# A change to a kernel

A Trainium2 kernel in Tile. Each change is traced through the code before it is run; then its result is given, and at the end why.

## The inputs

From the reference program:

~~~python
D_MODEL = 1024
BATCH = 1
SEQ = 2048
DEPTH = 1
CTX_LEN = 256
GRID_W = 64
D_MIX = 2 * D_MODEL
W_BR = D_MIX // 4
NORM_EPS = 1e-6
HY_ORDER = 2
HY_EMB = 33
HY_BANDS = (HY_EMB - 1) // 2
HY_HID = 64
HY_SHORT = 3
HY_TARGET = 1e-2
HY_MIN_DECAY = math.log(HY_TARGET) / 1.5
HY_MAX_DECAY = math.log(HY_TARGET) / 0.3
HY_EPS = 1e-6
RG_HEADS = 8
RG_HD = W_BR // RG_HEADS
RG_C = 8.0
RG_CONV = 4
HG_DK = 128
HG_HEADS = W_BR // HG_DK
HG_CHUNK = 64
M2_HD = 64
M2_HEADS = W_BR // M2_HD
M2_GROUPS = 2
M2_STATE = 128
M2_CONV = 4
M2_CHUNK = 64
M2_XBC = W_BR + 2 * M2_GROUPS * M2_STATE
PIECES = (3 * W_BR, W_BR, W_BR, W_BR, W_BR, W_BR, W_BR, W_BR, W_BR, M2_XBC, M2_HEADS, W_BR)
IN_COLS = sum(PIECES)
SPLIT_IDX = tuple(int(v) for v in np.cumsum(PIECES)[:-1])
kernel_name = 'hybrid_hyena_rglru_hgrn2_ssd_prefix'
_first_inputs = setup_inputs
_narrow_inputs = setup_inputs
~~~

The reference program's inputs, by name, type and shape:

~~~text
x: float32 [1, 2048, 1024]
c: float32 [1, 1024]
ctx: float32 [1, 256, 1024]
c_ctx: float32 [1024]
w_mod: float32 [1, 1024, 3072]
b_mod: float32 [1, 3072]
norm_w: float32 [1, 1024]
w_in: float32 [1, 1024, 7176]
w_out: float32 [1, 2048, 1024]
hy_conv_w: float32 [1, 3, 1536]
hy_conv_b: float32 [1, 1536]
hy_w1: float32 [1, 33, 64]
hy_b1: float32 [1, 64]
hy_w2: float32 [1, 64, 64]
hy_b2: float32 [1, 64]
hy_w3: float32 [1, 64, 2048]
hy_freq: float32 [1, 64]
hy_skip: float32 [1, 2, 512]
rg_conv_w: float32 [1, 2, 4, 512]
rg_conv_b: float32 [1, 2, 512]
rg_wa: float32 [1, 2, 8, 64, 64]
rg_ba: float32 [1, 2, 512]
rg_wx: float32 [1, 2, 8, 64, 64]
rg_bx: float32 [1, 2, 512]
rg_lam: float32 [1, 2, 512]
hg_lb: float32 [1, 2, 512]
hg_norm_w: float32 [1, 512]
m2_conv_w: float32 [1, 2, 4, 1024]
m2_conv_b: float32 [1, 2, 1024]
m2_dt_bias: float32 [1, 2, 8]
m2_a_log: float32 [1, 2, 8]
m2_d: float32 [1, 2, 8]
m2_norm_w: float32 [1, 512]
final_norm_w: float32 [1024]
~~~

## The kernel

This version passes the check below. Parts that the changes do not touch are left out, as marked.

~~~python
import math
from contextlib import ExitStack
from itertools import chain
import numpy as np
import concourse.bass as bass
import concourse.tile as tile
from concourse import mybir
from concourse._compat import with_exitstack
F32 = mybir.dt.float32
F32R = mybir.dt.float32r
I32 = mybir.dt.int32
BF16 = mybir.dt.bfloat16
AF = mybir.ActivationFunctionType
ALU = mybir.AluOpType
AX = mybir.AxisListType
PSUM = bass.MemoryType.PSUM
DRAM = bass.MemoryType.DRAM
D = 1024
KD = D // 128
NL = 2048
NC = 256
NT = NC + NL
W = 512
CH = 128
EPS = 1e-6
C_HY, C_GHY, C_RG, C_GRG, C_Q, C_FF, C_FB, C_V, C_GHG, C_XBC, C_DT, C_GM2 = (
    0, 1536, 2048, 2560, 3072, 3584, 4096, 4608, 5120, 5632, 6656, 6664)
def _layout():
    rows = {}
    n = 0
    for name, r in (
        ("c", 8), ("c_ctx", 8), ("b_mod", 24), ("norm_w", 8),
        ("hy_conv_w", 36), ("hy_conv_b", 12),
        ("rg_conv_w", 32), ("rg_conv_b", 8), ("rg_ba", 8), ("rg_bx", 8), ("rg_lam", 8),
        ("m2_conv_w", 64), ("m2_conv_b", 16), ("hg_lb", 8), ("hy_skip", 8),
    ):
        rows[name] = (n, r)
        n += r
    return rows, n
PROWS, NPROWS = _layout()
NPT = (NPROWS + 127) // 128
def host_constants():
    f = np.float32
    n = NL
    t = np.linspace(0.0, 1.0, n, dtype=f)[:, None]
    bands = np.linspace(1e-4, 15, 16, dtype=f)[None]
    ang = f(2.0 * math.pi / n) * np.arange(n, dtype=f)[:, None] * bands
    emb = np.concatenate([t, np.cos(ang), -np.sin(ang)], axis=-1).T
    zt = np.zeros((2, 64, n // 2))
    zt[:, :33] = emb.reshape(33, 2, n // 2).transpose(1, 0, 2)
    lo, hi = math.log(1e-2) / 1.5, math.log(1e-2) / 0.3
    deltas = np.abs(np.linspace(lo, hi, W, dtype=f))
    win = np.exp(-t * deltas).T
    win = np.concatenate([win, np.zeros((W, 1))], axis=1)
    n2 = np.arange(128)[:, None, None]
    k1 = np.arange(17)[None, :, None]
    k2 = np.arange(128)[None, None, :]
    ph = 2.0 * math.pi * ((n2 * (k1 + 32 * k2)) % 4096) / 4096.0
    ec, es = np.cos(ph), np.sin(ph)
    ef = np.stack([ec, es, -es], axis=2)
    eg = np.stack([ec, es - ec, -es - ec], axis=2)
    for k in (0, 16):
        eg[:, k] = np.stack([0.0 * ec[:, k], ec[:, k], -es[:, k]], axis=1)
    wk = np.where((np.arange(17) == 0) | (np.arange(17) == 16), 1.0, 2.0)[None, :, None] / 4096.0
    ict, ist = np.transpose(ec, (2, 1, 0)) * wk, np.transpose(es, (2, 1, 0)) * wk
    ei = np.stack([ict, ist, -ist], axis=2)
    d1 = np.zeros((8, 16, 32, 8))
    dk = np.zeros((4, 32, 32, 4))
    d2 = np.zeros((32, 4, 4, 16))
    n1 = np.arange(16)
    for j in range(32):
# ... lines 72 to 83 left out
    gt = (s[:, None] > s[None, :])
    lvl = np.zeros((2, 4, 32, 6, 32))
    u = np.arange(32)
    lvl[:, :, :, 0, :] = np.eye(32)
# ... lines 88 to 94 left out
    return {
        "k_zt": g(zt.reshape(128, n // 2)), "k_win": g(win),
        "k_ef": g(ef), "k_eg": g(eg), "k_ei": g(ei),
        "k_d1": g(d1.reshape(128, 256)), "k_d2": g(d2.reshape(128, 64)),
        "k_dk": g(dk.reshape(128, 128)),
        "k_tri": g(np.stack([ident, le, gt, le.T, gt.T], axis=1)),
        "k_t64": g(np.stack([le & near, gt & near, le.T & near, gt.T & near], axis=1)),
        "k_lvl": g(lvl.reshape(2, 128, 6 * 32).transpose(1, 0, 2)),
    }
def weave(*streams, stop=False):
    live = [[g, 0.0, total] for g, total in streams]
    while live:
        s = min(live, key=lambda t: t[1] / t[2])
        cost = next(s[0], None)
        if cost is not None:
            s[1] += max(cost, 1e-3)
            continue
        if stop and s[0] is streams[0][0]:
            return
        live.remove(s)
# ... lines 115 to 128 left out
def pipelined(streams):
    live = []
    for s in chain(streams, [None] * 8):
        live = ([s] if s is not None else []) + live
        kept = []
        for g in live:
            c = next(g, None)
            if c is not None:
                kept.append(g)
                yield c
        live = kept
def run(*streams):
    for g in streams:
        for _ in g:
            pass
class Kern:
    def __init__(self, ctx, tc, a):
        self.ctx, self.tc, self.nc, self.a = ctx, tc, tc.nc, a
        self.const = self.pool(ctx, "const")
        self.mid = None
        self.dr = ctx.enter_context(tc.tile_pool(name="dr", bufs=1, space=DRAM))
        self.pmap, self.turn, self.ready = {}, {}, {}
        self.silu = True
        self.evac = self.nc.scalar.copy
    def pool(self, e, name, bufs=1, side="left"):
        return e.enter_context(self.tc.tile_pool(name=name, bufs=bufs, side=side, reuse_waits="tile"))
    def banks(self, e, name, side, tags, more=False, **names):
        p = e.enter_context(self.tc.tile_pool(name=name, bufs=1, space=PSUM, side=side, reuse_waits="tile"))
        for n, t in chain(((t, t) for t in tags), names.items()):
            old = self.pmap.get(n, [])
            self.pmap[n] = [(p, t, tags[t])] * tags[t] + (old if more else [])
            if more:
                e.callback(self.pmap.__setitem__, n, old)
    def pst(self, name):
        slots = self.pmap[name]
        self.turn[name] = i = self.turn.get(name, -1) + 1
        p, tag, n = slots[i % len(slots)]
        return p.tile([128, 512], F32, tag=tag, name=name, bufs=n)
    def dt(self, name, shape):
        return self.dr.tile(list(shape), F32, tag=name, name=name)
    def mm(self, out, lhsT, rhs, start, stop):
        self.nc.tensor.matmul(out=out, lhsT=lhsT, rhs=rhs, start=start, stop=stop)
    def mm3(self, out, l, r, first, last):
        (lh, ll), (rh, rl) = l, r
        self.mm(out, lh, rh, first, False)
        self.mm(out, lh, rl, False, False)
        self.mm(out, ll, rh, False, last)
    def tr(self, out, in_):
        self.nc.tensor.transpose(out=out, in_=in_, identity=self.ident)
    def params(self):
        nc, a, const = self.nc, self.a, self.const
        tri = const.tile([128, 5, 128], F32, name="tri")
        nc.sync.dma_start(out=tri, in_=a["k_tri"])
        self.ident = tri[:, 0, :]
        self.tri = tri
        lvl = self.mid.tile([128, 2, 6, 32], F32, name="lvl")
        nc.sync.dma_start(out=lvl, in_=a["k_lvl"].rearrange("p d (l t) -> p d l t", l=6))
        self.lvl = lvl
        ones = const.tile([128, 128], F32, name="ones")
        nc.vector.memset(ones, 1.0)
        self.ones = ones
        cols = const.tile([128, NPT * 128], F32, name="cols")
        with ExitStack() as e:
            p = self.pool(e, "prm")
            for i in range(NPT):
                r = min(128, NPROWS - i * 128)
                t = p.tile([128, 128], F32, name=f"prow{i}")
                nc.sync.dma_start(out=t[:r], in_=a["params"][i * 128:i * 128 + r])
                q = self.pst("prt")
                nc.tensor.transpose(out=q[:, :r], in_=t[:r], identity=self.ident[:r, :r])
                nc.scalar.copy(out=cols[:, i * 128:i * 128 + r], in_=q[:, :r])
        self.cols = cols
        self.epsb = const.tile([128, 1], F32, name="epsb")
        nc.vector.memset(self.epsb, EPS)
    def col(self, name, i=0, n=None):
        o, r = PROWS[name]
        return self.cols[:, o + i:o + i + (n or 1)]
    def bcast_rows(self, dst, src, n):
        for o in range(0, n, 512):
            m = min(512, n - o)
            q = self.pst("bc")
            self.mm(q[:, :m], self.ones[0:1, :], src[0:1, o:o + m], True, True)
            self.nc.scalar.copy(out=dst[:, o:o + m], in_=q[:, :m])
    def rstd(self, out, ss, inv_n, pool, w, tag):
        nc = self.nc
        v = pool.tile([128, w], F32, tag=f"{tag}v", name=f"{tag}v")
        r = pool.tile([128, w], F32, tag=f"{tag}r", name=f"{tag}r")
        t = pool.tile([128, w], F32, tag=f"{tag}t", name=f"{tag}t")
        nc.vector.tensor_scalar(out=v, in0=ss, scalar1=inv_n, scalar2=EPS, op0=ALU.mult, op1=ALU.add)
        nc.scalar.activation(out=r, in_=v, func=AF.Sqrt)
        nc.vector.reciprocal(out=r, in_=r)
        nc.vector.tensor_tensor(out=t, in0=r, in1=r, op=ALU.mult)
        nc.vector.tensor_tensor(out=t, in0=t, in1=v, op=ALU.mult)
        nc.vector.tensor_scalar(out=t, in0=t, scalar1=-0.5, scalar2=1.5, op0=ALU.mult, op1=ALU.add)
        nc.vector.tensor_tensor(out=out, in0=r, in1=t, op=ALU.mult)
    def modulation(self, p):
        nc, a, const = self.nc, self.a, self.const
        self.sc = const.tile([128, 8, 2], F32, name="sc")
        self.sh = const.tile([128, 8, 2], F32, name="sh")
        self.gb = const.tile([128, D], F32, name="gb")
        cond = p.tile([128, 8, 32], F32, name="cond")
        nc.vector.memset(cond, 0.0)
        o, _ = PROWS["c"]
        sg = p.tile([128, 16], F32, name="csg")
        nc.scalar.activation(out=sg, in_=self.cols[:, o:o + 16], func=AF.Silu)
        nc.vector.tensor_copy(out=cond[:, :, 0:2], in_=sg.rearrange("p (s k) -> p k s", s=2))
        brow = p.tile([1, D], F32, name="brow")
        nc.sync.dma_start(out=brow, in_=a["b_mod"][0:1, 2 * D:3 * D])
        cols = p.tile([128, 32], F32, name="mcol")
        self.sel = p.tile([128, 1], F32, name="msel")
        nc.vector.tensor_reduce(
            out=self.sel, in_=self.ident.rearrange("p (k s) -> p k s", s=32)[:, :, 0:1].rearrange("p k s -> p (k s)"),
            op=ALU.add, axis=AX.X)
        for j in range(24):
            wt = p.tile([128, 8, 128], F32, tag="wm", name="wm", bufs=4)
# ... lines 244 to 248 left out
            r = p.tile([128, 128], F32, tag="mrow", name="mrow", bufs=2)
            nc.scalar.copy(out=r, in_=q[:, :128])
            if j < 16:
                t = q[:, 128:256]
                self.tr(t, r)
                tv = t.rearrange("p (k s) -> p s k", s=32)[:, 0:2]
                nc.vector.tensor_reduce(out=cols[:, 2 * j:2 * j + 2], in_=tv, op=ALU.add, axis=AX.X)
            else:
                c = slice((j - 16) * 128, (j - 15) * 128)
# ... lines 258 to 270 left out
    def h_tiles(self, n, pool, name):
        return [pool.tile([128, 8, n], F32R, tag=f"{w}{n}", name=f"{w}{name}", bufs=1) for w in ("hi", "lo")]
    def load_h(self, h, src, t0, n, s, xp):
        nc = self.nc
        hi, lo = h
        for u in range(0, n, 256):
            xt = [xp.tile([128, D], F32, tag="x", name="x", bufs=4) for i in range(2)]
            ss = xp.tile([128, 4], F32, tag="ss", name="ss", bufs=2)
            rs = xp.tile([128, 2], F32, tag="rs", name="rs", bufs=2)
            for i in range(2):
                nc.sync.dma_start(out=xt[i], in_=src[t0 + u + i * 128:t0 + u + (i + 1) * 128, :])
                for c in range(2):
                    sq = xp.tile([128, 2, 256], F32, tag="h", name="sq", bufs=2)
# ... lines 284 to 291 left out
            for k in range(0, 8, 2):
                q = self.pst("xT")
                t = xp.tile([128, 2, 256], F32, tag="h", name="h", bufs=2)
# ... lines 295 to 303 left out
                eng.tensor_tensor(
                    out=lo[:, k:k + 2, u:u + 256], in0=t, in1=hi[:, k:k + 2, u:u + 256], op=ALU.subtract)
                yield 0.44
    def spill(self):
        d = self.dt
        self.HY = [d(f"HY{i}", [W, NL]) for i in range(3)]
        self.G1 = d("G1", [128, 4, NL])
        self.U2 = d("U2", [128, 4, NT])
        self.G3 = d("G3", [128, 4, NL])
        self.Q = d("Q", [128, 4, NT])
        self.Z = [d("ZF", [128, 4, NT]), d("ZB", [128, 4, NT])]
        self.V = d("V", [NT, W])
        self.G8 = d("G8", [NL, W])
        self.X9 = d("X9", [128, 8, NT])
        self.DT = d("DT", [NT, 8])
        self.G11 = d("G11", [NL, W])
    def weights(self, c0, n, wp):
        nc = self.nc
        if c0 in self.ready:
            return self.ready.pop(c0)
        raw = wp.tile([128, 8, 260], F32, tag="wraw", name="wraw", bufs=1)
        nc.sync.dma_start(
            out=raw[:, :, :n], in_=self.a["w_in"][0, :, c0:c0 + n].rearrange("(k p) c -> p k c", p=128))
        hi = wp.tile([128, 8, 260], F32R, tag="whi", name="whi")
        lo = wp.tile([128, 8, 260], F32R, tag="wlo", name="wlo")
        self.evac(out=hi[:, :, :n], in_=raw[:, :, :n])
        nc.gpsimd.tensor_tensor(out=lo[:, :, :n], in0=raw[:, :, :n], in1=hi[:, :, :n], op=ALU.subtract)
        return hi, lo
    def gate(self, out, q):
        nc = self.nc
        if self.silu:
            nc.scalar.activation(out=out, in_=q, func=AF.Silu)
            return
        nc.scalar.activation(out=out, in_=q, func=AF.Sigmoid)
        nc.vector.tensor_tensor(out=out, in0=out, in1=q, op=ALU.mult)
    def conv_cm(self, c0, j):
        nc = self.nc
        def emit(w, block):
            (hi, lo), u0, n = block
            wh, wl = w
            t0 = u0 - NC
            first, last = t0 == 0, t0 + n == NL
            for r in (j, j + 1):
                q = self.pst("pq")
# ... lines 348 to 352 left out
                u = self.yp.tile([128, n + 4], F32, tag="hu", name="hu")
# ... lines 354 to 363 left out
                y = self.yp.tile([128, n + 4], F32, tag="hv", name="hv")[:, a:b]
                cw = lambda t: self.hcw[:, t, r:r + 1]
                nc.scalar.activation(out=y, in_=u[:, a + 1:b + 1], func=AF.Identity, scale=cw(1), bias=cw(3))
                for t in (0, 2):
# ... lines 368 to 371 left out
                    z = self.yp.tile([128, n + 4], F32, tag="hz", name="hz")[:, a:b]
# ... lines 373 to 375 left out
                if r >= 8:
                    g = self.yp.tile([128, n + 4], F32, tag="hg", name="hg")[:, a:b]
# ... lines 378 to 382 left out
    def cm(self, c0, j, dst, ep, gate=False, ctx=True, base=0):
        nc = self.nc
        def emit(w, block):
            (hi, lo), u0, n = block
            wh, wl = w
            for e in range(2):
# ... lines 389 to 394 left out
                st = ep.tile([128, 512], F32, tag="st", name="st")
# ... lines 396 to 403 left out
        def emit(w, block):
            (hi, lo), u0, nt = block
            wh, wl = w
            for i in range(nt // 128):
                q = self.pst("pt")
                t = slice(i * 128, (i + 1) * 128)
                for k in range(8):
                    self.mm3(q[:, :n], (hi[:, k, t], lo[:, k, t]), (wh[:, k, :n], wl[:, k, :n]), k == 0, k == 7)
                    if k < 7:
                        yield 0.33
                put(u0 + i * 128, q)
                yield 0.33
# ... lines 416 to 442 left out
    def cost(tasks, blocks):
        return sum(10.4 * b[2] / 512 for t in tasks for b in blocks if t[2] or b[1] >= NC)
    def columns(self, ep):
        nc = self.nc
        def put_v(o):
            def f(u, q):
                st = ep.tile([128, 260], F32, tag="sv", name="sv")
                self.evac(out=st[:, :256], in_=q[:, :256])
                nc.sync.dma_start(out=self.V[u:u + 128, o:o + 256], in_=st[:, :256])
            return f
        def put_gate(dst, wrow, o):
            def f(u, q):
                st = ep.tile([128, 260], F32, tag="sv", name="sv")
                self.gate(st[:, :256], q[:, :256])
                nc.gpsimd.tensor_tensor(out=st[:, :256], in0=st[:, :256], in1=wrow[:, o:o + 256], op=ALU.mult)
                nc.sync.dma_start(out=dst[u - NC:u - NC + 128, o:o + 256], in_=st[:, :256])
            return f
        def put_dg(u, q):
            st = ep.tile([128, 260], F32, tag="sv", name="sv")
            nc.scalar.copy(out=st[:, 0:8], in_=q[:, 0:8])
            nc.sync.dma_start(out=self.DT[u:u + 128, :], in_=st[:, 0:8])
            if u >= NC:
                self.gate(st[:, 8:260], q[:, 8:260])
                nc.sync.dma_start(out=self.G11[u - NC:u - NC + 128, 0:252], in_=st[:, 8:260])
        def put_g2(u, q):
            st = ep.tile([128, 260], F32, tag="sv", name="sv")
            self.gate(st, q[:, :260])
            nc.sync.dma_start(out=self.G11[u - NC:u - NC + 128, 252:512], in_=st)
# ... lines 471 to 484 left out
    def row(self, t, ap, name):
        n = t.shape[1]
        with ExitStack() as e_:
            p = self.pool(e_, f"row{name}")
            r = p.tile([1, n], F32, name=f"r{name}")
            self.nc.sync.dma_start(out=r, in_=ap)
            self.bcast_rows(t, r, n)
    def hy_mlp(self, hold, window):
        nc, a, tc = self.nc, self.a, self.tc
        self.hs = [hold.tile([128, NL], F32R, name=f"hs{i}") for i in range(2)]
        self.w3h = hold.tile([128, 4 * W], F32R, name="w3h")
        self.w3l = hold.tile([64, 4 * W], F32R, name="w3l")
        with ExitStack() as e_:
            p = self.pool(e_, "fl", side="right")
            zt = p.tile([128, NL // 2], F32, name="zt")
            nc.sync.dma_start(out=zt, in_=a["k_zt"])
            ws = p.tile([128, 259], F32, name="mlp")
            nc.sync.dma_start(out=ws, in_=a["mlp"])
            w1, w2, bf = ws[:, 0:128], ws[:, 128:256], ws[:, 256:259]
            w3 = p.tile([128, 4 * W], F32, name="w3")
            for e in range(2):
                nc.sync.dma_start(out=w3[e * 64:(e + 1) * 64, :], in_=a["hy_w3"][0])
            window(0)
            nc.gpsimd.tensor_copy(out=self.w3h, in_=w3)
            fb = p.tile([128, 2], F32, name="fb")
            nc.vector.tensor_scalar(out=fb, in0=bf[:, 0:2], scalar1=bf[:, 2:3], scalar2=None, op0=ALU.mult)
            nc.gpsimd.tensor_tensor(out=self.w3l, in0=w3[:64], in1=self.w3h[:64], op=ALU.subtract)
            h = p.tile([128, NL // 2], F32, name="h1")
            for layer in range(2):
                for b in range(2):
                    s = slice(b * 512, (b + 1) * 512)
                    q = self.pst("fq")
                    self.mm(q, *((w2, h[:, s]) if layer else (w1, zt[:, s])), True, True)
                    x = p.tile([128, 512], F32, tag="fx", name="fx", bufs=2)
                    kk = p.tile([128, 512], F32, tag="fk", name="fk", bufs=2)
                    nc.scalar.activation(
                        out=x, in_=q, func=AF.Identity, scale=bf[:, 2:3], bias=fb[:, layer:layer + 1])
                    if layer == 0:
                        self.sin(h[:, s], x, kk)
                        continue
                    o = x
                    self.sin(o, x, kk)
                    hi = p.tile([128, 512], F32R, tag="fh", name="fh", bufs=2)
                    lo = p.tile([128, 512], F32R, tag="fg", name="fg", bufs=2)
                    nc.scalar.copy(out=hi, in_=o)
                    nc.vector.tensor_tensor(out=lo, in0=o, in1=hi, op=ALU.subtract)
                    for e in range(2):
                        r = slice(e * 64, (e + 1) * 64)
                        c = slice(e * 1024 + b * 512, e * 1024 + (b + 1) * 512)
                        nc.scalar.copy(out=self.hs[0][0:64, c], in_=hi[r])
                        nc.vector.tensor_copy(out=self.hs[0][64:128, c], in_=lo[r])
            nc.gpsimd.tensor_copy(out=self.hs[1][:, 0:1], in_=self.hs[0][:, 0:1])
            nc.gpsimd.tensor_copy(out=self.hs[1][:, 1:1024], in_=self.hs[0][:, NL - 1:1024:-1])
            nc.vector.tensor_copy(out=self.hs[1][:, 1024:], in_=self.hs[0][:, 1024:0:-1])
    def hy_taps(self, z, win, o, ct):
        nc = self.nc
        ab = z.tile([128, 8], F32, tag="ab", name="ab", bufs=2)
        i = o * 4 + ct
        for n, (d, b) in enumerate(((0, 1), (1, 0), (1, 1), (0, 0))):
            t = z.tile([128, 1024], F32, tag="taps", name="taps", bufs=3)
            c0 = o * 2 * W + d * W + ct * 128
            for e in range(2):
                r = slice(b * 1024 + e * 512, b * 1024 + (e + 1) * 512)
                q = self.pst("fq")
                self.mm(q, self.w3h[:, c0:c0 + 128], self.hs[d][:, r], True, False)
                self.mm(q, self.w3l[:, c0:c0 + 128], self.hs[d][:64, r], False, True)
                w = win[:, NL - r.start:NL - r.stop:-1] if d else win[:, r]
                nc.vector.tensor_tensor(out=t[:, e * 512:(e + 1) * 512], in0=q, in1=w, op=ALU.mult)
                yield 0.86
            j = z.tile([128, 1024], BF16, tag="fj", name="fj", bufs=1)
            nc.scalar.activation(out=j, in_=t, func=AF.Abs, accum_out=ab[:, n:n + 1])
            if n == 3:
                nc.vector.tensor_reduce(out=ab[:, 4:5], in_=ab[:, 0:4], op=ALU.add, axis=AX.X)
                nc.vector.tensor_scalar(out=ab[:, 5:6], in0=ab[:, 4:5], scalar1=1e-6, scalar2=None, op0=ALU.add)
                nc.vector.reciprocal(out=self.hnr[:, i:i + 1], in_=ab[:, 5:6])
                nc.vector.scalar_tensor_tensor(
                    out=t[:, 0:1], in0=ab[:, 5:6], scalar=self.col("hy_skip", i), in1=t[:, 0:1],
                    op0=ALU.mult, op1=ALU.add)
            nc.sync.dma_start(out=self.KT[o][ct][:, d * NL + b * 1024:d * NL + (b + 1) * 1024], in_=t)
        yield 0.0
    def conv_setup(self):
        nc = self.nc
        nc.vector.tensor_copy(out=self.hcw[:, 0:3], in_=self.col("hy_conv_w", 0, 36).rearrange("p (t j) -> p t j", t=3))
        nc.vector.tensor_copy(out=self.hcw[:, 3], in_=self.col("hy_conv_b", 0, 12))
        nc.vector.tensor_tensor(
            out=self.hcw[:, :, 4:12], in0=self.hcw[:, :, 4:12],
            in1=self.hnr.unsqueeze(1).to_broadcast([128, 4, 8]), op=ALU.mult)
    def hy_load(self, z, u, i):
        if u < 8:
            src = self.KT[u % 2][u // 2].rearrange("(g c) (m n) -> (c m) g n", c=4, m=32)
            self.zz[u, i] = z.tile([128, 16, 128], F32, tag="zz", name="zz", bufs=3)
            self.nc.sync.dma_start(out=self.zz[u, i], in_=src[:, i * 16:i * 16 + 16])
    def hy_spectrum(self, z, eg, dk, u):
        nc = self.nc
        o, cq = u % 2, u // 2
        A = z.tile([128, 32, 128], F32, tag="A", name="A", bufs=1)
        for g in range(0, 32, 4):
            if g % 16 == 0:
                self.hy_load(z, u + (g + 16) // 32, 1 - g // 16)
                zz = self.zz[u, g // 16]
            q = self.pst("f1")
            for i in range(4):
                self.mm(q[:, i * 128:(i + 1) * 128], zz[:, g % 16 + i, :], dk, True, True)
            out = A[:, :, g * 4:g * 4 + 16].rearrange("p j (g c) -> p g j c", c=4)
            in_ = q.rearrange("p (g j c) -> p g j c", g=4, j=32)
            if g % 8:
                nc.vector.tensor_copy(out=out, in_=in_)
            else:
                nc.scalar.copy(out=out, in_=in_)
            yield 0.87
        for k in (0, 16) + tuple(range(1, 16)):
            jr, ji = self.jj(k)
            if k % 3 == 1 and k < 16:
                S = z.tile([128, 3, 128], F32, tag="AS", name="AS", bufs=2)
                nc.gpsimd.tensor_tensor(
                    out=S, in0=A[:, 2 * k:2 * k + 5:2], in1=A[:, 2 * k + 1:2 * k + 6:2], op=ALU.add)
# ... lines 601 to 607 left out
            ks = z.tile([128, 2, 128], F32, tag="ks", name="ks", bufs=4)
            if ji is None:
                nc.scalar.copy(out=ks, in_=q3[:, 1:3])
            else:
                t = z.tile([128, 128], F32, tag="kt", name="kt", bufs=2)
# ... lines 613 to 618 left out
    def jj(k1):
        return (0, None) if k1 == 0 else (1, None) if k1 == 16 else (2 * k1, 2 * k1 + 1)
    def sin(self, out, x, k):
        nc = self.nc
        big = 1.5 * 2.0 ** 23
        c1 = 6.28125
        nc.vector.tensor_scalar(out=k, in0=x, scalar1=1.0 / (2 * math.pi), scalar2=big, op0=ALU.mult, op1=ALU.add)
        nc.vector.tensor_scalar(out=k, in0=k, scalar1=big, scalar2=None, op0=ALU.subtract)
        for c in (c1, 2 * math.pi - c1):
            nc.vector.scalar_tensor_tensor(out=x, in0=k, scalar=-c, in1=x, op0=ALU.mult, op1=ALU.add)
        pi = float(np.nextafter(np.float32(math.pi), np.float32(0)))
        nc.vector.tensor_scalar(out=x, in0=x, scalar1=pi, scalar2=-pi, op0=ALU.min, op1=ALU.max)
        nc.scalar.activation(out=out, in_=x, func=AF.Sin)
    def fft1(self, A, c0, zs, d1, eng):
        nc = self.nc
        q = self.pst("f1")
        for i, zt in enumerate(zs):
            self.mm(q[:, i * 256:(i + 1) * 256], zt, d1, True, True)
        n = len(zs)
        dst = A[:, :, c0:c0 + 8 * n].rearrange("p j (g c) -> p g j c", c=8)
        src = q[:, :n * 256].rearrange("p (g j c) -> p g j c", g=n, j=32)
        if eng:
            nc.vector.tensor_copy(out=dst, in_=src)
        else:
            nc.scalar.copy(out=dst, in_=src)
    def hy_fft(self, p, v, ea, pa):
        nc, a = self.nc, self.a
        self.BH = self.dt("BH", [W, NL])
        zview = lambda t, i: t[i * 32:(i + 1) * 32, :].rearrange("(g c) (m n) -> (c m) g n", c=8, m=16)
        d1 = p.tile([128, 256], F32, name="d1")
        nc.sync.dma_start(out=d1, in_=a["k_d1"])
        d2 = p.tile([128, 64], F32, name="d2")
        nc.sync.dma_start(out=d2, in_=a["k_d2"])
        for hf in range(2):
            A = pa.tile([128, 32, 256], F32, tag="A", name="A")
            B = p.tile([128, 64, 32, 4], F32, tag="B", name="B")
            for i in range(8):
                z = v.tile([128, 4, 128], F32, tag="z", name="z")
# ... lines 657 to 666 left out
    def hy_freq(self, hf, o, k1, v, A, B):
# ... lines 668 to 670 left out
        ks = v.tile([128, 2, 256], F32, tag="ks", name="ks")
        nc.sync.dma_start(out=ks, in_=self.KS[o][:, k1, :, ch])
        ef = v.tile([128, 3, 128], F32, tag="ef", name="ef")
        nc.sync.dma_start(out=ef, in_=a["k_ef"][:, k1])
        ei = v.tile([128, 3, 128], F32, tag="ei", name="ei")
# ... lines 676 to 683 left out
        t1 = v.tile([128, 2, 256], F32, tag="t1", name="t1")
        t2 = v.tile([128, 2, 256], F32, tag="t2", name="t2")
        y = v.tile([128, 2, 256], F32, tag="y", name="y")
        kb = lambda s: ks[:, s].unsqueeze(1).to_broadcast([128, 2, 256])
        nc.vector.tensor_tensor(out=t1, in0=x3, in1=kb(0), op=ALU.mult)
        nc.vector.tensor_tensor(out=t2, in0=x3, in1=kb(1), op=ALU.mult)
        nc.gpsimd.tensor_tensor(out=y[:, 0], in0=t1[:, 0], in1=t2[:, 1], op=ALU.subtract)
        nc.gpsimd.tensor_tensor(out=y[:, 1], in0=t1[:, 1], in1=t2[:, 0], op=ALU.add)
        yield 1.73
# ... lines 693 to 705 left out
    def hy_back(self, hf, o, i, v, A, B, d1, d2, zview):
        nc = self.nc
        xg = v.tile([128, 4, 128], F32, tag="xg", name="xg")
        nc.sync.dma_start(out=xg, in_=zview(self.HY[o + 1], hf * 8 + i))
        T = v.tile([128, 2, 512], F32, tag="T", name="T")
# ... lines 711 to 722 left out
        z = v.tile([128, 4, 128], F32, tag="z", name="z")
# ... lines 724 to 731 left out
    def exp(self, out, y, pool, shape, tag):
        nc = self.nc
        n = pool.tile(shape, F32, tag=f"{tag}n", name=f"{tag}n")
        s = pool.tile(shape, I32, tag=f"{tag}s", name=f"{tag}s")
        stt = lambda o, i, c, j, o0, o1: nc.vector.scalar_tensor_tensor(
            out=o, in0=i, scalar=c, in1=j, op0=o0, op1=o1)
        ts = lambda o, i, c0, c1, o0, o1: nc.vector.tensor_scalar(
            out=o, in0=i, scalar1=c0, scalar2=c1, op0=o0, op1=o1)
        magic = 1.5 * 2.0 ** 23
        ts(n, y, math.log2(math.e), magic, ALU.mult, ALU.add)
        nc.vector.tensor_scalar(out=n, in0=n, scalar1=magic, scalar2=None, op0=ALU.subtract)
        ts(s, n, 2.0 ** 23, 127 * 2.0 ** 23, ALU.mult, ALU.add)
        stt(y, n, -0.693359375, y, ALU.mult, ALU.add)
        stt(y, n, 0.693359375 - math.log(2.0), y, ALU.mult, ALU.add)
        yield 0.1
        nc.vector.tensor_scalar(out=n, in0=y, scalar1=1.0 / 5040, scalar2=None, op0=ALU.mult)
        for f in (720, 120, 24, 6, 2, 1):
            stt(n, n, 1.0 / f, y, ALU.add, ALU.mult)
        stt(out, n, 1.0, s.bitcast(F32), ALU.add, ALU.mult)
        yield 0.1
    def softplus(self, out, x, pool, shape, tag):
        nc = self.nc
        t = lambda n: pool.tile(shape, F32, tag=f"{tag}{n}", name=f"{tag}{n}")
        e, w, z = t("e"), t("w"), t("z")
        nc.scalar.activation(out=w, in_=x, func=AF.Abs)
        nc.vector.tensor_scalar(out=w, in0=w, scalar1=-1.0, scalar2=-87.0, op0=ALU.mult, op1=ALU.max)
        yield from self.exp(e, w, pool, shape, tag + "x")
        nc.vector.tensor_scalar(out=w, in0=e, scalar1=2.0, scalar2=None, op0=ALU.add)
        nc.vector.reciprocal(out=w, in_=w)
# ... lines 761 to 770 left out
    def rg_weights(self, pool):
        nc, a = self.nc, self.a
        self.rgw = pool.tile([128, 2, 2, 4, 128], F32, name="rgw", bufs=1)
        nc.gpsimd.memset(self.rgw, 0.0)
        for g, nm in enumerate(("rg_wa", "rg_wx")):
            for e in range(2):
                for d in range(2):
                    nc.sync.dma_start(
                        out=self.rgw[e * 64:(e + 1) * 64, g, d, :, e * 64:(e + 1) * 64],
                        in_=a[nm][0, d].rearrange("(t e) i j -> e i t j", e=2)[e])
    def rg_setup(self):
        nc, const = self.nc, self.const
        self.rgs = const.tile([128, 2, 8], F32, name="rgs")
        with ExitStack() as e_:
            p = self.pool(e_, "rgp")
            x = p.tile([128, 8], F32, name="rlx")
            sp = p.tile([128, 8], F32, name="rlsp")
            nc.vector.tensor_scalar(
                out=x, in0=self.col("rg_lam", 0, 8), scalar1=-1.0, scalar2=None, op0=ALU.mult)
            run(self.softplus(sp, x, p, [128, 8], "rl"))
            nc.vector.tensor_scalar(out=self.rgs[:, 0], in0=sp, scalar1=-8.0, scalar2=None, op0=ALU.mult)
            nc.vector.tensor_scalar(out=self.rgs[:, 1], in0=sp, scalar1=4.0, scalar2=None, op0=ALU.mult)
    def rg(self, p):
        self.BR = self.dt("BR", [128, 4, NL])
        self.YR = self.dt("YR", [128, 4, NL])
        self.queued = None
        self.rgst = p.tile([128, 2, 4], F32, name="rgst", bufs=1)
# ... lines 798 to 806 left out
    def rg_front(self, p, d, t0, n):
        nc = self.nc
        lat = t0 >= 0
        seq0, seqn = (NC, NL) if lat else (0, NC)
        t0 = max(t0, 0)
        u = p.tile([128, 4, 515], F32, tag="ru", name="ru", bufs=1)
# ... lines 813 to 820 left out
        for c in range(4):
            if c % 2 == 0:
                xs.append(p.tile([128, 2, 512], F32, tag="rxc", name="rxc", bufs=4)[:, :, :n])
# ... lines 824 to 833 left out
    def queue(self, ins):
        if self.queued is not None:
            self.tc.add_manual_dep(
                ins.ins, self.queued.ins.name,
                mybir.DependencyInfo(mybir.DependencyClass.NoSync, mybir.DependencyReason.DATA))
        self.queued = ins
    def rg_unit(self, p, st):
        nc = self.nc
        d, t0, n, lat, xs = st
        T = lambda nm, b: p.tile([128, 2, 512], F32, tag=nm, name=nm, bufs=b)[:, :, :n]
        rs, aas = [], []
        for c in range(4):
# ... lines 846 to 849 left out
            gi = p.tile([128, 512], F32, tag="rgi", name="rgi", bufs=2)[:, :n]
# ... lines 851 to 889 left out
    def hg_setup(self):
        nc, const = self.nc, self.mid
        self.hlb = const.tile([128, 2, 8], F32, name="hlb")
        lb, om = self.hlb[:, 0], self.hlb[:, 1]
        x = self.col("hg_lb", 0, 8)
        with ExitStack() as e_:
            p = self.pool(e_, "hgp")
            e = p.tile([128, 8], F32, name="hle")
            sm = p.tile([128, 8], F32, name="hls")
            nc.vector.tensor_tensor(out=e, in0=x, in1=x, op=ALU.subtract)
            nc.scalar.activation(out=e, in_=e, func=AF.Exp)
            nc.vector.reciprocal(out=sm, in_=e)
            nc.vector.tensor_tensor(out=e, in0=e, in1=sm, op=ALU.mult)
            nc.vector.tensor_tensor(out=lb, in0=e, in1=e, op=ALU.subtract)
            nc.vector.tensor_scalar(out=om, in0=lb, scalar1=-1.0, scalar2=1.0, op0=ALU.mult, op1=ALU.add)
        self.att = [const.tile([128, 4, 128], F32, name=f"att{d}") for d in range(2)]
        for t in self.att:
            nc.gpsimd.memset(t, 0.0)
        self.YF = self.dt("YF", [NL, W])
        self.YH = self.dt("YH", [NL, W])
        self.hss = self.const.tile([128, 16, 4], F32, name="hss")
        self.S = {}
# ... lines 912 to 927 left out
    def hg_front(self, p, hd, d, u0, n):
# ... lines 929 to 934 left out
        z = p.tile([128, 512], F32, tag="gz", name="gz")[:, :n]
        nc.sync.dma_start(out=z, in_=self.Z[d][:, hd, u0:u0 + n])
        v = p.tile([128, 4, 128], F32, tag="gv", name="gv")[:, :m]
        nc.sync.dma_start(out=v, in_=self.V[u0:u0 + n, hc].rearrange("(c s) e -> s c e", s=128))
        X = p.tile([128, 2, 512], F32, tag="gX", name="gX")
        tot = p.tile([128, 1024], F32, tag="gt", name="gt")
# ... lines 941 to 946 left out
        if lat:
            q = p.tile([128, 512], F32, tag="gq", name="gq")
# ... lines 949 to 953 left out
    def hg_levels(self, p, st):
# ... lines 955 to 957 left out
        if lat:
            lq = [self.pst("lq0"), self.pst("lq1")]
            aq = self.pst("aq")
            w = p.tile([128, 6, 4, 32], F32, tag="gw", name="gw", bufs=1)
            def level(l):
                lv = lq[l // 3].rearrange("p (l c t) -> p l c t", l=4, t=32)
                for c in range(m):
                    for b in range(4):
                        s = slice(c * 128 + b * 32, c * 128 + b * 32 + 32)
                        self.mm(lv[b * 32:(b + 1) * 32, l % 3, c, :], X[:, ik, s], X[:, iq, s], True, True)
                return m * 4 * 0.023
            def masked(e):
                nc.vector.tensor_tensor(
                    out=w[:, 3 * e:3 * e + 3, :m],
                    in0=lq[e].rearrange("p (l c t) -> p l c t", l=4, t=32)[:, :3, :m],
                    in1=self.lvl[:, d, 3 * e:3 * e + 3].unsqueeze(2).to_broadcast([128, 3, m, 32]), op=ALU.mult)
            def top(h):
                for c in range(m):
                    for b in range(0, 128, 2 * h):
                        s0, t0 = (b, b + h) if d == 0 else (b + h, b)
                        self.mm(aq[s0:s0 + h, c * 128 + t0:c * 128 + t0 + h],
                                X[:, ik, c * 128 + s0:c * 128 + s0 + h],
                                X[:, iq, c * 128 + t0:c * 128 + t0 + h], True, True)
                return 0.25
# ... lines 982 to 1005 left out
        if lat:
            at = self.att[d]
            a32 = p.tile([128, 4, 32], F32, tag="ga", name="ga")
            nc.vector.tensor_reduce(
                out=a32[:, :m], in_=w[:, :, :m].rearrange("p l c t -> p c t l"), op=ALU.add, axis=AX.X)
            for b in range(4):
                s = slice(b * 32, (b + 1) * 32)
# ... lines 1013 to 1018 left out
    def hg_back(self, p, st):
# ... lines 1020 to 1025 left out
        kt = p.tile([128, 4, 128], F32, tag="gk", name="gk")[:, :m]
# ... lines 1027 to 1035 left out
        for c in order:
            s = slice(c * 128, (c + 1) * 128)
            S = Ss[c] = self.S.get((hd, d))
            S2 = p.tile([128, 128], F32, tag="gS", name="S", bufs=6)
            if c == order[-1]:
                S2 = self.mid.tile([128, 128], F32, tag=f"S{hd}{d}", name="S", bufs=2)
# ... lines 1042 to 1047 left out
        if lat:
# ... lines 1049 to 1058 left out
            y = p.tile([128, 4, 128], F32, tag="gy", name="gy")
# ... lines 1060 to 1064 left out
            else:
                nc.sync.dma_start(out=y[:, :m], in_=yd(self.YF))
                nc.vector.tensor_tensor(out=y[:, :m], in0=y[:, :m], in1=ov[:, :m], op=ALU.add)
                sq = p.tile([128, 128], F32, tag="gs", name="gs")
# ... lines 1069 to 1073 left out
    def m2_conv(self, p):
# ... lines 1075 to 1077 left out
        for j in range(8):
            ctx = j < 6
            u = nxt
            for d in range(2):
                cw = lambda t: self.col("m2_conv_w", d * 32 + t * 8 + j)
                for t0, n in ([(-1, NC)] if ctx else []) + [(0, 1024), (1024, 1024)]:
                    b0 = 3 if t0 < 0 else 6 + NC + t0
                    y = p.tile([128, 1024], F32, tag="my", name="my", bufs=5)[:, :n]
# ... lines 1086 to 1098 left out
    def m2_load(self, p, j):
        nc = self.nc
        u = p.tile([128, NT + 9], F32, tag="mu", name="mu", bufs=2)
# ... lines 1102 to 1105 left out
        raw = p.tile([128, NL], F32, tag="mr", name="mr", bufs=1)
# ... lines 1107 to 1111 left out
    def m2_setup(self, p):
        nc, a = self.nc, self.a
        nch = NT // CH
        N = 8 * nch
        self.MP = self.dt("MP", [128, 10 * N + 16])
        T = lambda n, *sh: p.tile(list(sh), F32, name=n)
# ... lines 1118 to 1145 left out
        nc.vector.tensor_scalar(
            out=al, in0=bc[:, 16:32], scalar1=-87.0, scalar2=89.0, op0=ALU.max, op1=ALU.min)
        yield from self.exp(ea, al, p, [128, 16], "me")
        nc.vector.tensor_scalar(out=ea, in0=ea, scalar1=-1.0, scalar2=None, op0=ALU.mult)
        rows = (slice(0, 36), slice(64, 100))
# ... lines 1151 to 1170 left out
        for r, st in zip(rows, (1, -1)):
            v = at[r][:, :, ::st]
            nc.vector.tensor_tensor(out=v[:, :, 1:], in0=cs[r][:, :, 1:], in1=cs[r][:, :, :63], op=ALU.subtract)
            nc.vector.tensor_copy(out=v[:, :, 0:1], in_=cs[r][:, :, 0:1])
        tt = T("mtt", 128, 8)
# ... lines 1176 to 1204 left out
        for d, st in enumerate((1, -1)):
            for e in range(2):
                for o, z0, n in ((2, 0, 16), (0, 48, 2)):
                    nc.vector.tensor_tensor(
                        out=tf[:, d, e, o:o + n][:, ::st], in0=sc[:, d, z0 + e + 1:z0 + e + 2 * n:2],
                        in1=sc[:, d, z0 + e:z0 + e + 2 * n - 1:2], op=ALU.subtract)
        tx = T("mtx", 8, 4 * N)
        nc.vector.tensor_tensor(
# ... lines 1213 to 1229 left out
    def m2_load_setup(self, const):
        nc = self.nc
        nch = NT // CH
        N = 8 * nch
        mp = const.tile([128, 10 * N + 16], F32, name="mpr")
# ... lines 1235 to 1239 left out
        R = lambda nm: [const.tile([128, nch, 8], F32R, name=f"{nm}{d}") for d in range(2)]
        self.mAh, self.mAl = R("mAh"), R("mAl")
        for d in range(2):
            A = mp[:, 5 * d * N:(5 * d + 1) * N].rearrange("p (q h) -> p q h", h=8)
            nc.gpsimd.tensor_copy(out=self.mAh[d], in_=A)
            nc.gpsimd.tensor_tensor(out=self.mAl[d], in0=A, in1=self.mAh[d], op=ALU.subtract)
        self.trir = const.tile([128, 5, 128], F32R, name="trir")
        nc.gpsimd.tensor_copy(out=self.trir, in_=self.tri)
        self.MS = {}
        self.YM0 = self.dt("YM0", [NL, W])
        self.YM = self.dt("YM", [NL, W])
    def m2_scan(self, p):
        seq = [(0, 0), (0, 1), (1, 1), (1, 0)] + [(0, q) for q in range(2, 18)] + [(1, q) for q in range(17, 1, -1)]
        nxt = yield from self.m2_front(p, *seq[0])
        for i in range(len(seq)):
            st, nxt = nxt, None
            if i + 1 < len(seq):
                nxt = yield from self.m2_front(p, *seq[i + 1])
            yield from self.m2_back(p, st)
    def m2_front(self, p, d, q):
        nc = self.nc
        lat = q >= 2
        if (q % 2 == 0) == (d == 0):
            nj = 8 if lat else 6
            self.cx = p.tile([128, 8, 256], F32, tag="cx", name="cx")
            nc.sync.dma_start(
                out=self.cx[:, :nj], in_=self.XC[d][:, :nj, q // 2 * 256:q // 2 * 256 + 256])
        X = self.cx[:, :, q % 2 * 128:(q % 2 + 1) * 128]
# ... lines 1268 to 1270 left out
        if lat:
            R = [p.tile([128, 8, 128], F32R, tag=f"cR{i}", name="cR") for i in range(2)]
# ... lines 1273 to 1281 left out
        xd = p.tile([128, 512], F32, tag="cxd", name="cxd")
        nc.vector.tensor_tensor(out=h3(xd), in0=h3(xq), in1=hb(self.mdt[d][:, q]), op=ALU.mult)
        xw = p.tile([128, 512], F32, tag="cxw", name="cxw")
        nc.gpsimd.tensor_tensor(out=h3(xw), in0=h3(xd), in1=hb(self.mED[d][:, q]), op=ALU.mult)
        bt = p.tile([128, 256], F32, tag="cbt", name="cbt")
# ... lines 1287 to 1289 left out
        if lat:
            y = p.tile([128, 512], F32, tag="cy", name="cy")
# ... lines 1292 to 1294 left out
            gm = p.tile([128, 2, 128], F32, tag="cgm", name="cgm")
# ... lines 1296 to 1298 left out
            L = p.tile([128, 8, 128], F32, tag="cL", name="cL")
            for g in range(2):
                hs = slice(g * 4, g * 4 + 4)
                sq = self.pst("sq")
                for i, r in enumerate(R):
                    self.mm(sq, self.trir[:, 2 if d == 0 else 4], r[:, hs].rearrange("p h t -> p (h t)"), i == 0, i == 1)
                nc.scalar.activation(out=L[:, hs].rearrange("p h t -> p (h t)"), in_=sq, func=AF.Exp)
                nc.vector.tensor_tensor(
                    out=L[:, hs], in0=L[:, hs], in1=gm[:, g].unsqueeze(1).to_broadcast([128, 4, 128]), op=ALU.mult)
                yield 0.6
        return d, q, lat, X, xd, xw, bt, y, L
    def m2_back(self, p, st):
# ... lines 1311 to 1314 left out
        S = self.MS.get(d)
        if lat:
# ... lines 1317 to 1319 left out
            t = p.tile([128, 512], F32, tag="ct", name="ct")
# ... lines 1321 to 1327 left out
            if d == 1:
                t2 = p.tile([128, 512], F32, tag="ct2", name="ct2")
# ... lines 1330 to 1339 left out
        S2 = p.tile([128, 512], F32, tag=f"cS{d}", name="cS")
# ... lines 1341 to 1347 left out
    def out_rows(self, r):
        self.fw, self.m2w = r.tile([128, D], F32, name="fw"), r.tile([128, W], F32, name="m2w")
        self.row(self.fw, self.a["final_norm_w"].unsqueeze(0), "fw")
        self.row(self.m2w, self.a["m2_norm_w"][0:1, :], "m2w")
        self.wo = {}
    def out_weights(self, p, v, ks):
        nc, a = self.nc, self.a
        for k in ks:
            wh = p.tile([128, D], F32R, name=f"woh{k}")
            wl = p.tile([128, D], F32R, name=f"wol{k}")
            w = v.tile([128, D], F32, tag="xr", name="wr")
            nc.sync.dma_start(out=w, in_=a["w_out"][0, k * 128:(k + 1) * 128, :])
            nc.vector.tensor_tensor(out=w, in0=w, in1=self.gb, op=ALU.mult)
            nc.scalar.copy(out=wh, in_=w)
            (nc.vector if k % 2 else nc.gpsimd).tensor_tensor(out=wl, in0=w, in1=wh, op=ALU.subtract)
            self.wo[k] = wh, wl
            yield 1.0
    def out_tiles(self, x, out, v, order, rest):
        nc = self.nc
        self.hrs = v.tile([128, 64], F32, name="hrs", bufs=1)
        self.rstd(self.hrs, self.hss.rearrange("p t h -> p (t h)"), 1.0 / 128, v, 64, "hr")
        T = lambda nm, n=W, bufs=2: v.tile([128, n], F32, tag=nm, name=nm, bufs=bufs)
# ... lines 1370 to 1399 left out
    def out_source(self, v, j, i):
        nc = self.nc
        t = slice(i * 128, (i + 1) * 128)
        T = lambda nm, n=W, bufs=2: v.tile([128, n], F32, tag=nm, name=nm, bufs=bufs)
# ... lines 1404 to 1435 left out
        hi = v.tile([128, W], F32R, tag="bh", name="bh", bufs=6)
        lo = v.tile([128, W], F32R, tag="bl", name="bl", bufs=6)
        nc.scalar.copy(out=hi, in_=b)
        (nc.vector if j >= 2 else nc.gpsimd).tensor_tensor(out=lo, in0=b, in1=hi, op=ALU.subtract)
        return hi, lo
@with_exitstack
def tile_hybrid_mixer(ctx, tc, a, out):
    K = Kern(ctx, tc, a)
# ... lines 1444 to 1446 left out
    K.mid = K.pool(md, "mid")
# ... lines 1448 to 1451 left out
    A, B = [A0, A1], [B0, B1]
    def load(blk):
        blk[0] = K.h_tiles(512, hp[(blk[1] - NC) // 512 % 2], "l")
        yield from K.load_h(blk[0], x, blk[1] - NC, 512, 0, xp[0])
    K.hgw = K.const.tile([128, W], F32, name="hgw")
    K.edge = K.const.tile([128, 12, 2], F32, name="edge")
    K.hnr = K.const.tile([128, 8], F32, name="hnr")
    K.hcw = K.const.tile([128, 4, 12], F32, name="hcw")
    with ExitStack() as e:
        K.banks(e, "ps0", "left", {"sb": 5}, fq="sb", f1="sb", kq="sb")
        fs, z = K.pool(e, "fs"), K.pool(e, "fz")
        K.KS = [K.dt(f"KS{o}", [128, 17, 2, W]) for o in range(2)]
        K.KT = [[K.dt(f"KT{o}{ct}", [128, 2 * NL]) for ct in range(4)] for o in range(2)]
        eg = fs.tile([128, 17, 3, 128], F32, name="egk")
        dk = fs.tile([128, 128], F32, name="dk")
        K.zz = {}
        spectrum = lambda u: K.hy_spectrum(z, eg, dk, u)
        with ExitStack() as r, ExitStack() as m:
            hold, tp = K.pool(r, "hold", side="right"), K.pool(r, "ft", side="right")
            K.win = {}
            def window(ct):
                K.win[ct] = tp.tile([128, NL + 1], F32, tag="win", name="win")
                nc.sync.dma_start(out=K.win[ct], in_=a["k_win"][ct * 128:(ct + 1) * 128])
            K.hy_mlp(hold, window)
            K.params()
            def taps(u):
                if u % 2 == 0 and u:
                    window(u // 2)
                yield from K.hy_taps(tp, K.win[u // 2], u % 2, u // 2)
            mod = K.modulation(K.pool(m, "mod"))
            weave((chain(taps(0), taps(1)), 14.0), (mod, 1.6), stop=True)
            nc.sync.dma_start(out=dk, in_=a["k_dk"])
            nc.sync.dma_start(out=eg, in_=a["k_eg"])
            K.hy_load(z, 0, 0)
            K.row(K.hgw, a["hg_norm_w"][0:1, :], "hgw")
            K.spill()
            K.hg_setup()
            K.rg_setup()
            for u in range(6):
# ... lines 1491 to 1503 left out
    with ExitStack() as e:
        cp = K.pool(e, "hc")
        C = [None, 0, 256]
        def load_c():
            C[0] = K.h_tiles(256, cp, "c")
            yield from K.load_h(C[0], cx, 0, 256, 1, xp[0])
        run(K.project(part, [A0, C, A1], wp, head=(chain(load_c(), load(A1)), 6.0), then=ghy[0]))
# ... lines 1511 to 1519 left out
        K.silu = False
        K.yp, K.conv = K.pool(e, "yc", 2), nc.vector
        weave((K.hg_scan(p, ctxs + fwd[:8]), 8 * 6.0 + 8 * 0.7),
              (K.project(part, A, wp, then=gates[0]), K.cost(part, A)))
    K.silu = True
    with ExitStack() as e:
        xp[0] = K.pool(e, "hx2")
        run(K.project(gates, A, wp, tail=(load(B0), 4.0)))
# ... lines 1528 to 1533 left out
        K.evac = nc.vector.tensor_copy
        p = K.pool(e, "rg", 2)
        K.rg_weights(p)
        weave((K.rg(p), 66.0), (K.project(hg, B, wp, then=xbc[0]), K.cost(hg, B)))
# ... lines 1538 to 1541 left out
        K.silu, K.evac = False, nc.scalar.copy
        K.yp, K.conv = K.pool(e, "yc", 2), nc.gpsimd
        weave((K.hg_scan(p, fwd[8:] + bwd), 24 * 6.0), (K.project(part, B, wp, then=rest[0]), K.cost(part, B)))
    md.close()
    K.silu, K.evac = True, nc.scalar.copy
# ... lines 1547 to 1551 left out
        K.yp, K.conv = K.pool(e, "yc", 2), nc.gpsimd
# ... lines 1553 to 1576 left out
_OUT = "out_0_dram"
def kernel(**inputs):
# ... lines 1579 to 1583 left out
    w1, w2 = named["hy_w1"][0], named["hy_w2"][0]
    mlp = np.zeros((128, 259), w1.dtype)
    for e in range(2):
        mlp[e * 64:e * 64 + 33, e * 64:e * 64 + 64] = w1
# ... lines 1588 to 1590 left out
    arrays["mlp"] = mlp
    arrays["params"] = np.concatenate([named[k].reshape(-1, 128) for k in PROWS], axis=0)
    arrays.update(host_constants())
    arrays = {f"in_{k}_dram": v for k, v in arrays.items()}
    nc = bacc.Bacc("TRN2", target_bir_lowering=False, num_devices=1)
    a = {}
    for k, v in arrays.items():
        a[k[3:-5]] = nc.dram_tensor(k, v.shape, mybir.dt.from_np(v.dtype), kind="ExternalInput").ap()
    out = nc.dram_tensor(_OUT, (1, NL, D), F32, kind="ExternalOutput").ap()
# ... lines 1600 to 1604 left out
~~~

## The check

Each version is built for the chip and then run in the instruction-level simulator with its race detector on. The run must end, and the outputs must be finite and agree with the reference within bounds. A version can fail by a data race, a semaphore race, a deadlock, NaN or inf, wrong values, a read of memory that it has not written, or a refusal by the build. The simulator fills memory that was never written with NaN and refuses most reads of bytes that still belong to an earlier tile. Tile gives a tile its slot at its first write; tiles of one tag take their slots in the order in which the code first writes them, while other ready work may be reordered; a deadlock over slots is found when the kernel is built.

## Change 1, to the kernel above

~~~diff
--- before.py
+++ after.py
@@ -50,8 +50,8 @@
     zt[:, :33] = emb.reshape(33, 2, n // 2).transpose(1, 0, 2)
     lo, hi = math.log(1e-2) / 1.5, math.log(1e-2) / 0.3
     deltas = np.abs(np.linspace(lo, hi, W, dtype=f))
-    win = np.exp(-t * deltas).T
-    win = np.concatenate([win, np.zeros((W, 1))], axis=1)
+    win = np.concatenate([np.exp(-t[:512] * deltas).T, np.exp(-t[512:513] * deltas).T] +
+                         [np.exp(-t[i:i + 1] * deltas).T for i in range(0, n, 512)], axis=1)
     n2 = np.arange(128)[:, None, None]
     k1 = np.arange(17)[None, :, None]
     k2 = np.arange(128)[None, None, :]
@@ -533,7 +533,8 @@
                         c = slice(e * 1024 + b * 512, e * 1024 + (b + 1) * 512)
                         nc.scalar.copy(out=self.hs[0][0:64, c], in_=hi[r])
                         nc.vector.tensor_copy(out=self.hs[0][64:128, c], in_=lo[r])
-            nc.gpsimd.tensor_copy(out=self.hs[1][:, 0:1], in_=self.hs[0][:, 0:1])
+            nc.gpsimd.tensor_tensor(
+                out=self.hs[1][:, 0:1], in0=self.hs[0][:, 0:1], in1=self.hs[0][:, 0:1], op=ALU.subtract)
             nc.gpsimd.tensor_copy(out=self.hs[1][:, 1:1024], in_=self.hs[0][:, NL - 1:1024:-1])
             nc.vector.tensor_copy(out=self.hs[1][:, 1024:], in_=self.hs[0][:, 1024:0:-1])
     def hy_taps(self, z, win, o, ct):
@@ -548,8 +549,10 @@
                 q = self.pst("fq")
                 self.mm(q, self.w3h[:, c0:c0 + 128], self.hs[d][:, r], True, False)
                 self.mm(q, self.w3l[:, c0:c0 + 128], self.hs[d][:64, r], False, True)
-                w = win[:, NL - r.start:NL - r.stop:-1] if d else win[:, r]
-                nc.vector.tensor_tensor(out=t[:, e * 512:(e + 1) * 512], in0=q, in1=w, op=ALU.mult)
+                w, i = (win[:, 512:0:-1], 3 - r.start // 512) if d else (win[:, 0:512], r.start // 512)
+                nc.vector.scalar_tensor_tensor(
+                    out=t[:, e * 512:(e + 1) * 512], in0=q, scalar=win[:, 513 + i:514 + i], in1=w,
+                    op0=ALU.mult, op1=ALU.mult)
                 yield 0.86
             j = z.tile([128, 1024], BF16, tag="fj", name="fj", bufs=1)
             nc.scalar.activation(out=j, in_=t, func=AF.Abs, accum_out=ab[:, n:n + 1])
@@ -580,8 +583,9 @@
         A = z.tile([128, 32, 128], F32, tag="A", name="A", bufs=1)
         for g in range(0, 32, 4):
             if g % 16 == 0:
-                self.hy_load(z, u + (g + 16) // 32, 1 - g // 16)
                 zz = self.zz[u, g // 16]
+                if g:
+                    self.hy_load(z, u + 1, 0)
             q = self.pst("f1")
             for i in range(4):
                 self.mm(q[:, i * 128:(i + 1) * 128], zz[:, g % 16 + i, :], dk, True, True)
@@ -592,6 +596,7 @@
             else:
                 nc.scalar.copy(out=out, in_=in_)
             yield 0.87
+        self.hy_load(z, u + 1, 1)
         for k in (0, 16) + tuple(range(1, 16)):
             jr, ji = self.jj(k)
             if k % 3 == 1 and k < 16:
@@ -1470,7 +1475,7 @@
             hold, tp = K.pool(r, "hold", side="right"), K.pool(r, "ft", side="right")
             K.win = {}
             def window(ct):
-                K.win[ct] = tp.tile([128, NL + 1], F32, tag="win", name="win")
+                K.win[ct] = tp.tile([128, 517], F32, tag="win", name="win")
                 nc.sync.dma_start(out=K.win[ct], in_=a["k_win"][ct * 128:(ct + 1) * 128])
             K.hy_mlp(hold, window)
             K.params()
@@ -1482,7 +1487,8 @@
             weave((chain(taps(0), taps(1)), 14.0), (mod, 1.6), stop=True)
             nc.sync.dma_start(out=dk, in_=a["k_dk"])
             nc.sync.dma_start(out=eg, in_=a["k_eg"])
-            K.hy_load(z, 0, 0)
+            for i in range(2):
+                K.hy_load(z, 0, i)
             K.row(K.hgw, a["hg_norm_w"][0:1, :], "hgw")
             K.spill()
             K.hg_setup()
~~~

### Trace

1. The diff, hunk by hunk.
 - `host_constants`: `win` goes from [512, 2049] to 512 + 1 + 4 columns.
 - `hy_mlp`: column 0 of `hs[1]` becomes a GpSimd subtract of `hs[0][:, 0:1]` from itself.
 - `hy_taps`: the window multiply becomes `scalar_tensor_tensor`, with a [128,1] scalar from `win`; the line also assigns `w, i`.
 - `hy_spectrum`: the loads of tag `zz` (bufs 3) move; the second half of unit u+1 is loaded after the g loop.
 - `window`: tile `win` becomes [128, 517].
 - Prologue: `hy_load(z, 0, i)` for i = 0 and 1.

2. Table shape. `t` is [2048,1] and `deltas` is [512], so `np.exp(-t[:512] * deltas).T` is [512,512], `t[512:513]` gives [512,1], and `range(0, n, 512)` gives four columns of [512,1]. The total is 517. Columns 513 to 516 hold exp(-t·delta) at t indices 0, 512, 1024 and 1536. The tile and the DMA of `a["k_win"][ct * 128:(ct + 1) * 128]` are both 517 wide. The cast in `g` is in left-out lines, but the same function takes the old array. The tile shrinks, so no space sum is needed.

3. Does the factored window equal the old one? For d = 0, `r.start` is 0, 512, 1024 or 1536, and the index is 0 to 3. Column 513+index times columns 0..511 gives exp at 512·index + j, because t is linear up to rounding. For d = 1 the old slice ran from 2048 - r.start downward. The new one runs 512..1 with index 3 - r.start/512, so the top is 512·(3 - s/512) + 512 = 2048 - s. With s = 1536 the index is 0 and the run is 512..1, as before. These values agree.

4. The one exception is s = 0 at d = 1: the old column 2048 was zero, and the new product is not. The product there has `q` column 0, which is w3h and w3l against `hs[1][:, 0:1]`. That column is now x - x = 0 for finite x, so `q` is 0. The operands are SBUF F32R tiles on GpSimd, of which `w3l` is already an example as an output. `hs[0]` column 0 is written in the layer-1 loop, e = 0 and b = 0, before this line. The tap stays zero.

5. Operand legality of the new multiply: `in0=q` is the only PSUM tensor input, `in1` is SBUF, and the scalar is a [128,1] fp32 pointer. The Trainium skill's PSUM page allows VectorE one tensor input from PSUM and says that pointer scalars do not count. The output is SBUF fp32, 512 wide. The scalar column lies at 513 to 516, inside 517. This is legal.

6. Load order in `hy_spectrum`. The prologue writes (0,0) and (0,1). For u = 0: g = 0 uses (0,0); g = 16 uses (0,1) and loads (1,0) into the third slot; after the loop (1,1) takes the slot of (0,0), whose readers are the matmuls of g = 0..12. For u = 3, (3,0) and (3,1) were written in u = 2, and (4,0) and (4,1) follow. For u = 7, `if u < 8` skips unit 8. No key of `zz` is read before it is set, and three slots never need four live tiles.

7. Are `KT` rows written before those loads? `KT` of units 0 and 1 come from `weave((chain(taps(0), taps(1)), 14.0), ...)`, which ends only when stream 0 ends, so the prologue loads and those of unit 1 follow their writers. The loop `for u in range(6)` is mostly in left-out lines, so how taps(u+2) is woven with spectrum(u) is not printed. Unit u+1 was already loaded in part inside spectrum(u) before the change, so its taps must stand earlier in any arrangement that worked. DRAM tiles are tracked, which orders the accesses.

8. The name `i` in `hy_taps`. Before the loops the function sets `i = o * 4 + ct`, and the diff leaves that line. The new line, `w, i = (...)`, runs inside both loops in the same function scope. Is `i` read later? At `if n == 3:` there are `self.hnr[:, i:i + 1]` and `self.col("hy_skip", i)`, after the e loop.

9. Values by hand. The fourth pass is (d, b) = (0, 0). At e = 0, r.start = 0 and i = 0. At e = 1, r.start = 512 and i = 1. So at the n == 3 block `i` is 1 for every unit. For unit (o=0, ct=0) the intended column was 0; for (1,0) it was 4; for (1,3) it was 7. All eight units write `hnr[:, 1:2]`, and all use skip column 1.

10. Who else writes `hnr`? It is `K.const.tile([128, 8], F32, name="hnr")`, and no other printed line writes it. The only printed writer is the `reciprocal` of `hy_taps`. Columns 0 and 2 to 7 therefore keep the simulator's fill, which is NaN, since the const pool is open from the constructor on and lends its bytes to no other pool.

11. Who reads it? `conv_setup` multiplies `self.hcw[:, :, 4:12]` by `self.hnr.unsqueeze(1).to_broadcast([128, 4, 8])`, so all eight columns are read. `hcw` columns 4 and 6 to 11 become NaN. `conv_cm` uses `cw(1)` and `cw(3)` as scale and bias for those rows, so the HY stream for the gated parts becomes NaN. The call of `conv_setup` is in a left-out line, but it is the only printed writer of `hcw`, which `conv_cm` needs.

12. Could the build stop this? Tile orders the reader of `hnr` after its column writer, and `hnr` has its slot from the first write, so the unwritten columns raise no deadlock. Overwriting column 1 eight times is ordered on VectorE by the tracked dependencies. No race follows.

13. Weighing. The window arithmetic, the zeroed tap and the `zz` rotation hold. The reuse of `i` is certain on every schedule: seven of eight `hnr` columns are never written, and their NaN fill enters `hcw`. The wrong skip column would alone give wrong values, but finite ones, and NaN is met with it. The cause is a read of unwritten columns; since the fill is NaN and only bytes of an earlier tile are refused outright, the forecast is that NaN turns up in the `conv_setup` product, with a report of an unwritten read as the nearest alternative.

Verdict before the run: it produces NaN or inf (chance of passing: 3 in 100).

### Result

The version read memory that it had not written, or went out of bounds.

~~~text
RuntimeError: Attempt to read data for sbuf tensor hnr_71 (id: 8) accessed memory that's partially uninitialized
~~~

## Trying a fix

Steps 8 to 11 found this fault. The tensor `hnr_71` of the message is the [128, 8] tile of which, by step 9, only column 1 is written, so the broadcast read of step 11 meets seven unwritten columns. The window index needs its own name, leaving `i = o * 4 + ct` intact.

~~~diff
--- before.py
+++ after.py
@@ -550,7 +550,7 @@
                 self.mm(q, self.w3h[:, c0:c0 + 128], self.hs[d][:, r], True, False)
                 self.mm(q, self.w3l[:, c0:c0 + 128], self.hs[d][:64, r], False, True)
-                w, i = (win[:, 512:0:-1], 3 - r.start // 512) if d else (win[:, 0:512], r.start // 512)
+                w, k = (win[:, 512:0:-1], 3 - r.start // 512) if d else (win[:, 0:512], r.start // 512)
                 nc.vector.scalar_tensor_tensor(
-                    out=t[:, e * 512:(e + 1) * 512], in0=q, scalar=win[:, 513 + i:514 + i], in1=w,
+                    out=t[:, e * 512:(e + 1) * 512], in0=q, scalar=win[:, 513 + k:514 + k], in1=w,
                     op0=ALU.mult, op1=ALU.mult)
                 yield 0.86
~~~

With `k` as the window index, the eight units write `hnr` columns 0 to 7 and take their own skip columns. Nothing else in `hy_taps` uses `k`, and no tile or instruction is added. The factored window, the zero tap and the three `zz` slots recount correctly. The remaining risk is that the read of `hnr` hid a fault in the moved `KT` loads, whose weave is in left-out lines, or a small rounding difference; neither looks likely. Chance of passing: 92 in 100.

The patched version passed the check.

The run confirms that the index `k` cures the fault and that the factored window, the zeroed tap and the `zz` order pass together with it; no run tested those hunks singly, and the patched version was not run on a chip. The patch adds no ordering and gives up no part of the change.

## Why change 1 failed

The rule is that of Python scope in the kernel's code: a function, a generator included, has one scope for all its loops, so an assignment in an inner loop replaces the value that any later line of the function reads. The earlier kernel never assigned `i` in the inner loop, which kept the column index of the unit intact. The likely reader is `conv_setup`, whose call is in a left-out line.

A chip would be harmed (not run): seven scales would come from unwritten SBUF, the other from the last unit's norm, and seven units would use the wrong skip column.

The trace in hindsight. The forecast named the wrong kind of failure, though the cause was right. Steps 8 and 9 decided it, with `i` rewritten and ending at 1; the count of one written column and seven unwritten holds on recount.

Step 13 is false in "only bytes of an earlier tile are refused outright": the message refuses a read of a partly written tile. The run stopped there, so the NaN that steps 11 and 13 expect was never reached, though the column numbers of step 11 are right. The stated check also lists reading unwritten memory as a failure.

The patched version keeps the window split, the zeroed column and the `zz` order, which settles steps 3 to 7 as far as the simulator goes. Steps 7 and 11 rested in part on left-out lines.

To carry over. When a change adds an assignment inside an inner loop, check whether its name already holds a value that is read after that loop. If a tile is filled by such an index, count which columns get written; the simulator refuses most reads that take in an unwritten one.
